# A change to a kernel

A Trainium2 kernel in Tile. Each change is traced through the code before it is run; then its result is given, and at the end why.

## The inputs

From the reference program:

~~~python
D_MODEL = 1024
BATCH = 1
SEQ = 512
DEPTH = 2
DA_HEADS = 4
DA_QK_DIM = 64
DA_V_DIM = 2 * DA_QK_DIM
DA_ROT_DIM = DA_QK_DIM // 4
ROPE_THETA = 500000.0
Q_BLOCK = 128
RET_HEADS = 4
RET_QK_DIM = 32
RET_V_DIM = 2 * RET_QK_DIM
RET_THETA = 10000.0
RET_CHUNK = 128
POOL_GROUPS = 4
POOL_DIM = 64
POOL_WINDOWS = (2, 4, 8, 16)
DA_WIDTH = DA_HEADS * DA_V_DIM
RET_WIDTH = RET_HEADS * RET_V_DIM
POOL_WIDTH = POOL_GROUPS * POOL_DIM
MIX_WIDTH = DA_WIDTH + RET_WIDTH + POOL_WIDTH
SPLIT_SIZES = (DA_HEADS * 2 * DA_QK_DIM, DA_HEADS * 2 * DA_QK_DIM, DA_WIDTH,
               RET_HEADS * RET_QK_DIM, RET_HEADS * RET_QK_DIM, RET_WIDTH, RET_WIDTH,
               POOL_WIDTH)
IN_WIDTH = 2560
D_FF = 2816
CONV_WIDTH = 3
EPS = 1e-6
N_META = 16
GRID_W = 64
GLA_HEADS = 4
GLA_DK = 64
GLA_DV = 128
GLA_KEY = GLA_HEADS * GLA_DK
GLA_VAL = GLA_HEADS * GLA_DV
GLA_RANK = 16
GLA_TAU = 16.0
CHUNK = 64
ATT_HEADS = 8
ATT_KV_HEADS = 2
HEAD_DIM = 64
ATT_Q = ATT_HEADS * HEAD_DIM
def setup_inputs(seed=0):
    out = dict(first_inputs(seed))
    for name, value in second_inputs(seed + 1).items():
        if name != "x":
            out[name + "_2"] = value
    return out
def setup_inputs(seed=0):
    import zlib
    import numpy as np
    out = dict(_drawn_inputs(seed))
    spreads = {}
    factors = {'meta_tokens_2': 3.312,
     'norm_gains_2': 4.562,
     'gla_b2_2': 5.688,
     'gla_gn_2': 8.0,
     'q_norm_2': 8.0,
     'k_norm_2': 8.0,
     'b_merge_2': 8.0,
     'final_norm_2': 2.731}
    for name, (base, spread) in spreads.items():
        noise = np.random.default_rng([zlib.crc32(name.encode()), seed]).standard_normal(out[name].shape)
        drawn = base * np.exp(spread * noise) if base else spread * noise
        out[name] = __import__('jax').numpy.asarray(drawn.astype(out[name].dtype))
    for name, factor in factors.items():
        out[name] = (out[name] * factor).astype(out[name].dtype)
    return out
~~~

## The kernel

This version passes the check below. Parts that the changes do not touch are left out, as marked.

~~~python
import math
from contextlib import ExitStack
import numpy as np
import concourse.bacc as bacc
import concourse.bass as bass
import concourse.tile as tile
from concourse import mybir
from concourse._compat import with_exitstack
from concourse.bass_utils import run_bass_kernel_spmd
F32 = mybir.dt.float32
F32R = mybir.dt.float32r
BF16 = mybir.dt.bfloat16
# ... lines 13 to 16 left out
PSUM = bass.MemoryType.PSUM
D = 1024
NX = 512
NMETA = 16
T2 = NX + NMETA
NK = 8
DFF = 2816
NF = DFF // 128
L = 2
EPS = 1e-6
LAM_INIT = [0.8 - 0.6 * math.exp(-0.3 * l) for l in range(L)]
V1 = 213
V2 = 48
SW8 = [i + 8 if i < 8 else (i - 8 if i < 16 else i) for i in range(32)]
SW16 = [(i + 16) % 32 for i in range(32)]
NSLOT = 62
FA = (1.5, 0.8), (1.5, 0.8)
FQ = 4.0, 4.0
LAG = 2
PO = ()
PR = 0
NO = 2
NR = 5
FRL = 1.5
FRN = 2.0
VG = 3
RG = 9
# ... lines 44 to 50 stand in the diff
VQ = 1
UO = ((0, 1, 2, 3),) * 3 + ((3, 2, 1, 0),)
FD = (1.3, 1.3, 1.3, 1.3, 1.3, 1.3)
MID = 4
class Net:
    def __init__(self, ctx, tc, d):
        nc = self.nc = tc.nc
        self.tc = tc
        self.d = d
        self.n = 0
        self.xp = ctx.enter_context(tc.tile_pool(name="xp", bufs=1))
        self.cp = ctx.enter_context(tc.tile_pool(name="cp", bufs=1))
        self.sp = ctx.enter_context(tc.tile_pool(name="sp", bufs=NSLOT))
        self.mp = ctx.enter_context(tc.tile_pool(name="mp", bufs=24))
        self.qp = ctx.enter_context(tc.tile_pool(name="qp", bufs=8))
        self.wp = ctx.enter_context(tc.tile_pool(name="wp", bufs=4))
        self.pstack = ctx.enter_context(ExitStack())
        self.block = 0
        self.filler = iter(())
# ... lines 70 to 75 stand in the diff
        self.xt = [self.xp.tile([128, T2], F32, name=f"xt{k}") for k in range(NK)]
        nc.scalar.dma_start(self.v1[:, : 2 * V1], d["vec1"])
        nc.gpsimd.dma_start(self.cst, d["cst"])
        nc.scalar.dma_start(self.v2, d["vec2"])
        self.pre = []
        self.ident = self.cst[:, 0:128]
        self.c1024 = self.cst[:, 128:129]
        self.c128 = self.cst[:, 129:130]
        self.hm64 = self.cst[:, 130:132]
    def begin(self, srcs, T, g):
        nc = self.nc
        ws = [self.wtiles() for _ in srcs]
        c = slice(0, T)
        xs = []
        for k in range(0, NK, 2):
            for i, ((raw, _, _), s) in enumerate(zip(ws, srcs)):
                o = 128 * k % WU
                nc.sync.dma_start(raw[128 * k // WU][:, o : o + 256], s[:, 128 * k : 128 * k + 256])
                if i == 0:
                    nc.sync.dma_start(self.xt[k][:, :NX], self.d["x"][k])
            nc.sync.dma_start(self.xt[k + 1][:, :NX], self.d["x"][k + 1])
        for k in range(NK):
            nc.gpsimd.dma_start(self.xt[k][:, NX:T2], self.d["meta"][k])
        for k in range(0, NK, 2):
            u, c2 = 128 * k // WU, slice(128 * k % WU, 128 * k % WU + 256)
            for w in ws[:1]:
                self.wsplit(*(t[u] for t in w), c2)
            xs.append(self.xsplit(k, g(k), c))
            for w in ws[1:]:
                self.wsplit(*(t[u] for t in w), c2)
            xs.append(self.xsplit(k + 1, g(k + 1), c))
        self.pre = [w[1:] for w in ws]
        for k in range(NK):
            self.sumsq(k, self.xt[k][:, c], c)
        return xs
    def nm(self, s):
        self.n += 1
        return f"{s}_{self.n}"
# ... lines 114 to 130 left out
    def P(self, name):
        return self.psP.tile([128, 2, 512], F32, tag="P", name=self.nm(name))
    def S(self, name):
        return self.psS.tile([128, 512], F32, tag="S", name=self.nm(name))
# ... lines 135 to 138 left out
    @staticmethod
    def flat(p):
        return p.rearrange("p a b -> p (a b)")[:, 256 : 256 + T2]
    def fill(self, us):
        while us > 0:
            c = next(self.filler, None)
            if c is None:
                return
            us -= c
    def need(self, *keys):
        for k in keys:
            while k not in self.got:
                if next(self.filler, None) is None and k not in self.got:
                    raise KeyError(k)
        r = [self.got.pop(k) for k in keys]
        return r if len(r) > 1 else r[0]
    def drain(self):
        for _ in self.filler:
            pass
    def table(self, f, r):
        self.nc.scalar.activation(self.small("tab")[:1, :1], r[:1, :1], f, scale=0.0)
    def wload(self, src):
        if self.pre:
            return self.pre.pop(0)
        w = []
        for c in range(0, src.shape[-1], WU):
            n = min(WU, src.shape[-1] - c)
            raw, hi, lo = (self.wtile(t) for t in ("raw", "whi", "wlo"))
            self.nc.sync.dma_start(raw[:, :n], src[:, c : c + n])
            self.wsplit(raw, hi, lo, slice(0, n))
            w.append((hi, lo))
        return tuple(zip(*w))
    def wtiles(self):
        return tuple([self.wtile(t) for _ in range(1024 // WU)] for t in ("raw", "whi", "wlo"))
    def wtile(self, n):
        return self.wp.tile([128, WU], F32 if n in ("raw", "sum") else F32R, tag=n, name=self.nm(n), bufs=WB[n])
    @staticmethod
# ... lines 176 to 183 stand in the diff
        h = self.slot(name + "h", F32R)
        l = self.slot(name + "l", F32R)
        nc.scalar.activation(h[:, :T], a, AF.Copy)
        nc.vector.tensor_tensor(out=l[:, :T], in0=a, in1=h[:, :T], op=ALU.subtract)
        return h, l
    def mm(self, *a, **k):
# ... lines 190 to 195 stand in the diff
        whole = T == NX and len(halves) == 2
        for i, (a, b) in enumerate(((wh, xh), (wh, xl), (wl, xh))):
            st, sp = first and i == 0, last and i == 2
            lh = self.wcol(a, wc, M)
            if whole:
                self.mm(ps[:M, :], lhsT=lh, rhs=b[:, :NX], start=st, stop=sp)
                continue
            for h in halves:
                c = slice(0, 256) if h == 0 else slice(256, T)
                if T == NX:
                    o = ps[:M, c]
                else:
                    o = ps[:M, 0, 256:512] if h == 0 else ps[:M, 1, 0 : T - 256]
                self.mm(o, lhsT=lh, rhs=b[:, c], start=st, stop=sp)
    def outs(self, n, T, name="g", tag=None):
        if self.block == 1:
            ps = [(tag or self.A)(name) for _ in range(n)]
            return [(p, p) for p in ps]
        ps = [self.P(name) for _ in range(n)]
        return [(p[:, 0, :], p[:, 0, :]) if T == NX else (p, self.flat(p)) for p in ps]
    def group(self, srcs, xs, T, ps, halves=((0, 1),), r=None):
        ws = [self.wload(c) for c in srcs]
        rb = None
        for hv in halves:
            for k in range(NK):
                for w, o in zip(ws, ps):
                    self.mm3(o[0], w, k * 128, xs[k], T, k == 0, k == NK - 1, halves=hv)
                if r is not None and hv is halves[-1] and k == MID:
                    rb = self.stats2(r, T)
        return rb
    def job(self, key, srcs, xs, T, evac, M=128):
        us = (6 * 0.113 if T == T2 else 3 * 0.216)
        res = []
        for i, src in enumerate(srcs):
            w = self.wload(src)
            p = self.outs(1, T, tag=self.block == 1 and self.F)[0]
            for k in range(NK):
                self.mm3(p[0], w, k * M, xs[k], T, k == 0, k == NK - 1, M)
                yield us
            res.append(evac(i, p[1]))
        self.got[key] = res[0] if len(res) == 1 else res
    def xsplit(self, k, g, c=slice(0, NX), dst=None):
        if g is None:
            return None
        nc = self.nc
        x = self.xt[k][:, c]
        h, l = dst or (self.slot("xh", F32R), self.slot("xl", F32R))
        nc.scalar.activation(h[:, c], x, AF.Copy, scale=g)
        nc.vector.scalar_tensor_tensor(out=l[:, c], in0=x, scalar=g, in1=h[:, c], op0=ALU.mult, op1=ALU.subtract)
        return h, l
    def sumsq(self, k, src, c):
        nc = self.nc
        if k == 0:
            if c.start == 0:
                self.acc = self.slot("acc")
            nc.scalar.activation(self.acc[:, c], src, AF.Square)
        else:
            sq = self.slot("sq")
            nc.scalar.activation(sq[:, c], src, AF.Square)
            nc.vector.tensor_tensor(out=self.acc[:, c], in0=self.acc[:, c], in1=sq[:, c], op=ALU.add)
    def finish(self, k, T, g):
        c = slice(0, T)
        r = self.xsplit(k, g(k), c)
        self.sumsq(k, self.xt[k][:, c], c)
        if self.forms is not None and NK // 2 <= k < NK - 1:
            self.form(k - NK // 2, T, g)
        return r
    def form(self, k, T, g):
        nc = self.nc
        a, b = slice(0, T // 2), slice(T // 2, T)
        x1, x2 = self.xt[k], self.xt[k + NK // 2]
        g1, g2 = g(k), g(k + NK // 2)
        t, u, v = self.slot("tt"), self.slot("tu"), self.slot("tv")
        stt = lambda o, i, s, j: nc.vector.scalar_tensor_tensor(
            out=o, in0=i, scalar=s, in1=j, op0=ALU.mult, op1=ALU.subtract
        )
        nc.scalar.activation(t[:, a], x1[:, a], AF.Copy, scale=g1)
        stt(u[:, a], x1[:, b], g1, t[:, a])
        stt(v[:, a], x2[:, b], g2, u[:, a])
        nc.vector.tensor_tensor(out=u[:, b], in0=v[:, a], in1=t[:, a], op=ALU.subtract)
        stt(v[:, b], x2[:, a], g2, v[:, a])
        self.forms.append((self.split(u[:, :T], "fu"), self.split(v[:, :T], "fv")))
    def compact(self, sq, blocks, col, ps, off=0, stride=1):
# ... lines 279 to 284 left out
    def rsqrt(self, ps, blocks, w, f=None, scale=None):
# ... lines 286 to 288 left out
        m0 = 4 * w
        t = self.small("rs_t")
        if meta:
            nc.gpsimd.memset(t[:, m0:n], 1.0)
        parts = [(128, blocks[0], min(blocks[-1] + 1, 4))] + ([(NMETA, 4, 5)] if meta else [])
        for p, b0, b1 in parts:
            o, i = t[:p, w * b0 : w * b1], ps[:p, w * b0 : w * b1]
            if f is not None:
# ... lines 297 to 300 left out
            if scale is None:
                nc.vector.tensor_scalar(out=o, in0=i, scalar1=EPS, scalar2=None, op0=ALU.add)
            else:
                nc.vector.tensor_scalar(out=o, in0=i, scalar1=scale, scalar2=EPS, op0=ALU.mult, op1=ALU.add)
# ... lines 305 to 309 left out
        nc.vector.tensor_scalar(
            out=y.bitcast(I32), in0=a.bitcast(I32), scalar1=-1, scalar2=0x5F3759DF, op0=ALU.mult, op1=ALU.add
# ... lines 312 to 314 left out
        nc.vector.scalar_tensor_tensor(out=b, in0=a, scalar=-10.0 / 3, in1=a, op0=ALU.add, op1=ALU.mult)
        nc.vector.scalar_tensor_tensor(out=y, in0=b, scalar=5.0, in1=y, op0=ALU.add, op1=ALU.mult)
        nc.vector.scalar_tensor_tensor(out=a, in0=y, scalar=-0.5 * 0.375**3, in1=y, op0=ALU.mult, op1=ALU.mult)
        nc.vector.tensor_tensor(out=a, in0=a, in1=t, op=ALU.mult)
        nc.vector.scalar_tensor_tensor(out=y, in0=a, scalar=1.5 * 0.375, in1=y, op0=ALU.add, op1=ALU.mult)
# ... lines 320 to 333 left out
    def bc_ps(self, T):
        return self.S("bc") if T == NX else self.flat(self.P("bc"))
    def stats(self, T):
        ps = self.S("ssq")
# ... lines 338 to 340 left out
    def stats2(self, r, T):
        rb = self.slot("rbc")
        for bl in (range(4),) if T == NX else (range(4), (4,)):
            bc = self.S("bc")
# ... lines 345 to 347 left out
            self.nc.scalar.copy(rb[:, t0 : t0 + n], bc[:, :n])
        return rb
    def mul_r(self, ps, rb, name):
        T = ps.shape[-1]
        t = self.slot(name)
        self.nc.vector.tensor_tensor(out=t[:, :T], in0=ps, in1=rb[:, :T], op=ALU.mult)
        return t
    def rope(self, t, C, Sn, mask, T, name, pool=None):
# ... lines 356 to 359 left out
        (pool or nc.vector).tensor_tensor(out=o[:, :T], in0=t[:, :T], in1=C[:, :T], op=ALU.mult)
        nc.vector.tensor_tensor(out=s[:, :T], in0=s[:, :T], in1=Sn[:, :T], op=ALU.mult)
        nc.vector.tensor_tensor(out=o[:, :T], in0=o[:, :T], in1=s[:, :T], op=ALU.add)
        return o
    def load(self, name, src, n):
        t = self.slot(name)
        self.nc.gpsimd.dma_start(t[: src.shape[0], :n], src)
# ... lines 367 to 369 left out
    def evac_y(self, m, ps, c, gcol, y=None):
# ... lines 371 to 373 left out
        nc.scalar.activation(y[:, c], ps, AF.Copy, scale=gcol(m))
        return y
    def out1(self, srcs, ks, ins, ys, gcol, next_g, tn):
        nc = self.nc
        m0 = NK - len(srcs)
        ws = [[self.wload(s) for s in src] for src in srcs]
        ps = [[self.A("oh") for _ in srcs] for _ in range(2)]
        H = (slice(0, 256), slice(256, NX))
        rb = self.slot("rbp")
        for hf in range(2):
            c = H[hf]
            bl = (2 * hf, 2 * hf + 1)
            for i in range(len(srcs)):
                for n, (wi, col, k) in enumerate(ks):
                    self.mm3(
                        ps[hf][i], ws[i][wi], col, ins[k], NX, n == 0, n == len(ks) - 1, halves=(hf,)
# ... lines 390 to 392 left out
                self.evac_y(m0 + i, ps[hf][i][:, c], c, gcol, ys[m0 + i])
            pss = self.S("ssy")
            self.compact(self.acc, bl, self.c1024, pss)
            r = self.rsqrt(pss, bl, 1)
            bc = self.S("bcy")
            self.bcast(r, bl, bc)
            nc.scalar.copy(rb[:, c], bc[:, c])
        for hf in range(2):
            c = H[hf]
            cn = slice(256, tn) if hf else c
            if hf == 0:
                xs = []
            for k in range(NK):
                nc.vector.tensor_tensor(out=ys[k][:, c], in0=ys[k][:, c], in1=rb[:, c], op=ALU.mult)
                nc.vector.tensor_tensor(out=self.xt[k][:, c], in0=self.xt[k][:, c], in1=ys[k][:, c], op=ALU.add)
                if hf == 0:
                    xs.append((self.slot("xh", F32R), self.slot("xl", F32R)))
                self.xsplit(k, next_g(k), cn, xs[k])
            for k in range(NK):
                self.sumsq(k, self.xt[k][:, cn], cn)
        return xs
    def mixer1(self, l, xs):
        nc, d = self.nc, self.d
        wi = d["w_in"]
        T = NX
# ... lines 418 to 430 left out
        ps = self.outs(3, T)
        r = self.stats(NX)
        hv = ((0, 1),) if l == 0 else ((0,), (1,))
        rb = self.group([wi[l, 0], wi[l, 1], wi[l, 4]], xs, T, ps[:3], halves=hv, r=r)
# ... lines 435 to 524 left out
        def pool_half(i, p):
# ... lines 526 to 528 left out
            cur, sh, lo = u, 1, 0
            sums = []
            for _ in range(2 * i + 2):
                lo = lo + sh
# ... lines 533 to 536 left out
                cur, sh = s, sh * 2
# ... lines 538 to 565 left out
        pend = []
# ... lines 567 to 654 left out
        def s1(h, i):
# ... lines 656 to 660 left out
            qb = slice(n - 128, n)
            st = self.small("dst")
            scs = []
            for m in range(2):
                a = slice(64 * m, 64 * m + 64)
# ... lines 666 to 670 left out
                nc.vector.reduce_max(out=st[:, m : m + 1], in_=sc[:, :n], axis=AX.X)
            return st, scs
        def sB(h, i, st, scs):
# ... lines 674 to 677 left out
            p = [self.slot("dp") for _ in range(2)]
            for m in range(2):
                nc.scalar.activation(
                    p[m][:, :n], scs[m][:, :n], AF.Exp, scale=r8[:, i : i + 1], bias=st[:, 2 + m : 3 + m],
# ... lines 682 to 687 left out
            nc.vector.scalar_tensor_tensor(
                out=p[0][:, :n], in0=p[1][:, :n], scalar=st[:, 8:9], in1=p[0][:, :n], op0=ALU.mult, op1=ALU.add
# ... lines 690 to 692 left out
        def s2(h, i, p):
            n = 128 * (i + 1)
            tr = self.S("dtr")
# ... lines 696 to 698 left out
        def sD(h, i, tr):
            n = 128 * (i + 1)
            at = self.slot("dat")
            nc.scalar.copy(at[:, :n], tr[:, :n])
            return at
        od = {}
        def s3(h, i, at):
            if i == UO[h][0]:
                od[h] = self.S("od"), self.small("dss")
            o, ss = od[h]
            c = slice(128 * i, 128 * i + 128)
            for j in range(i + 1):
                nc.tensor.matmul(
                    o[:, c], lhsT=at[:, 128 * j : 128 * j + 128], rhs=vda[j][:, 128 * h : 128 * h + 128],
                    start=j == 0, stop=j == i,
                )
        def s4(h, i):
# ... lines 716 to 721 left out
            for _ in range(2):
                nc.vector.tensor_tensor(out=ss[:, 0:4], in0=ss[:, 0:4], in1=r1, op=ALU.mult)
            rv = self.rsqrt(ss, B4, 1, scale=1.0 / 128)
# ... lines 725 to 731 left out
        def fin2(os):
            tr = self.S("dto")
            for b in B4:
                c = slice(128 * b, 128 * b + 128)
# ... lines 736 to 738 left out
            nc.scalar.activation(h[:, V], tr, AF.Copy, scale=g)
            nc.vector.scalar_tensor_tensor(
                out=l[:, V], in0=tr, scalar=g, in1=h[:, V], op0=ALU.mult, op1=ALU.subtract
# ... lines 742 to 745 left out
        def wo_group(ms, tag):
            p = self.outs(len(ms), T, "wo", tag)
            w = [self.wload(d["w_out"][l, m]) for m in ms]
            wouts[ms] = (p, w)
            for n, k in enumerate(worder[:7]):
                while len(o_da) <= k if k < 4 else k not in mixl:
                    yield 1e9
                src = o_da[k] if k < 4 else mixl[k]
                for j in range(len(ms)):
                    self.mm3(p[j][0], w[j], 128 * k, src, T, n == 0, False)
                    yield 0.65
        def tail_jobs(t):
            yield from t
            yield from wo_group((0, 1), self.F)
# ... lines 760 to 765 left out
        def step(op, n):
            if not 0 <= n < N:
                return
            if op == "A":
                st_[n] = s1(*un[n])
            elif op == "B":
                st_[n] = sB(*un[n], *st_[n])
            elif op == "C":
                st_[n] = s2(*un[n], st_[n])
            elif op == "D":
                st_[n] = sD(*un[n], st_[n])
            elif op == "E":
                s3(*un[n], st_.pop(n))
            elif op == "F":
                f = s4(*un[n])
                if f:
                    q4.append((n, f))
            elif q4 and n >= q4[0][0]:
                fin2(q4.pop(0)[1])
        for n in range(N + 5):
            if n == RG:
                ret_gate()
            for o in ORD.split():
# ... lines 789 to 792 left out
        while q4:
            fin2(q4.pop(0)[1])
        self.fill(1e8)
        for _ in wo_group((2, 3), self.A):
            pass
        ys = []
        gcol = self.c1(l, 8)
        for ms in ((0, 1), (2, 3)):
            p, w = wouts[ms]
            for j, m in enumerate(ms):
                self.mm3(p[j][0], w[j], 128 * 3, o_da[3], T, False, True)
                ys.append(self.evac_y(m, p[j][1], V, gcol))
        mix = o_da + o_ret + o_pool
        p = self.outs(2, T, "wo")
        for j, m in enumerate((4, 5)):
            w = self.wload(d["w_out"][l, m])
            for n, k in enumerate(worder):
                self.mm3(p[j][0], w, 128 * k, mix[k], T, n == 0, n == NK - 1)
# ... lines 811 to 814 left out
    def mlp1(self, l, xs, next_g, tn):
        nc, d = self.nc, self.d
        V = slice(0, NX)
# ... lines 818 to 820 left out
        acts, pend = [], []
        def conv(m):
            cs = []
            for c, u in zip((m, m + NF), pend[m]):
                o = self.slot("cc")
                nc.scalar.activation(o[:, V], u[:, 16:T2], AF.Identity, scale=w2(c), bias=cb(c))
                for s, w in ((15, w1), (14, w0)):
                    nc.vector.scalar_tensor_tensor(
                        out=o[:, V], in0=u[:, s : s + NX], scalar=w(c), in1=o[:, V], op0=ALU.mult, op1=ALU.add
# ... lines 830 to 833 left out
            acts.append(self.split(cs[1][:, V], "ca"))
        self.psum(1)
        for m in range(NF):
            if m == 0:
                p4 = self.outs(4, NX, "up")
                p2 = self.outs(2, NX, "up", self.F)
                r = self.stats(NX)
                src = [up[l, i // 2 + NF * (i % 2)] for i in range(6)]
                self.group(src[:4], xs, NX, p4, halves=((0,), (1,)))
                self.group(src[4:5], xs, NX, p2[:1])
                rb = self.group(src[5:], xs, NX, p2[1:], r=r)
            if m < 3:
                ps = (p4 + p2)[2 * m : 2 * m + 2]
            else:
                ps = self.outs(2, NX, "up")
                for i in range(2):
                    self.group([up[l, m + NF * i]], xs, NX, ps[i : i + 1])
            us = []
            for p in ps:
                u = self.slot("cu")
                nc.gpsimd.memset(u[:, 14:16], 0.0)
                nc.vector.tensor_tensor(out=u[:, 16:T2], in0=p[1], in1=rb[:, V], op=ALU.mult)
                us.append(u)
            pend.append(us)
            if m >= 2:
                conv(m - 2)
        conv(NF - 2)
        conv(NF - 1)
        ys = []
        gcol = self.c1(l, 24)
        srcs = lambda m: d["w_down"][l, m]
        for m in range(NK - 1):
            p = self.outs(1, NX, "dn")[0]
            self.down(srcs(m), acts, NX, p)
            ys.append(self.evac_y(m, p[1], V, gcol))
        return self.out1(
            [[srcs(NK - 1)]], [(0, 128 * k, k) for k in range(NF)], acts, ys, gcol, next_g, tn
        )
    def down(self, src, acts, T, p):
        n = len(acts)
        for k in range(n):
            if 128 * k % WU == 0:
                w = self.wload(src[:, 128 * k : min(128 * k + WU, 128 * n)])
# ... lines 877 to 910 stand in the diff
            for i, (a, b) in enumerate(((0, 0), (0, 1), (1, 0))):
                self.mm(
# ... lines 913 to 957 stand in the diff
            r = self.stats(T)
            for n in (3,) + (1,) * (NR - 3):
                ps = self.outs(n, T, "gu")
                o = len(done)
                last = o + n == NR
                hv = ((0,), (1,)) if n > 1 else ((0, 1),)
                rb = self.group(srcs[o : o + n], xs, T, ps, halves=hv, r=r if last else None)
                for p in ps:
                    if last:
                        done.append(p[1])
                        continue
# ... lines 969 to 1044 stand in the diff
        ps = [self.outs(1, NX, "dn")[0][0] for _ in range(2)]
        m = NK - 1
        for hf in range(2):
            c = slice(256 * hf, 256 * hf + 256)
            bl = (2 * hf, 2 * hf + 1)
            n = len(acts)
            for k in range(n):
                self.mm3(ps[hf], ws, 128 * k, acts[k], NX, k == 0, k == n - 1, halves=(hf,))
            xv = self.xt[m][:, c]
            nc.vector.scalar_tensor_tensor(out=xv, in0=ps[hf][:, c], scalar=0.5, in1=xv, op0=ALU.mult, op1=ALU.add)
            self.sumsq(m, xv, c)
            pss = self.S("ssq")
            self.compact(self.acc, bl, self.c1024, pss)
            bc = self.S("bc")
            self.bcast(self.rsqrt(pss, bl, 1), bl, bc)
            self.finals(out, bc, c)
    def finals(self, out, rb, c):
        nc = self.nc
        for k in range(NK):
            y = self.slot("fy")
            nc.vector.scalar_tensor_tensor(
                out=y[:, c], in0=self.xt[k][:, c], scalar=self.v2[:, 2 * V2 + k : 2 * V2 + k + 1],
                in1=rb[:, c], op0=ALU.mult, op1=ALU.mult,
            )
            (nc.sync if k % 2 else nc.scalar).dma_start(out[k][:, c], y[:, c])
    def mixer2(self, l, xs, next_g):
        nc, d = self.nc, self.d
        last = l == L - 1
        T = T2
        TO = NX if last else T2
        B5 = range(5)
        BO = range(4 if last else 5)
        self.psum(2)
        w2 = d["w_in2"]
        PERM = lambda b: (128, b * 128) if b < 4 else (NMETA, NX)
        ropc = self.load("ropc", d["rope_ax"][0], T)
        rops = self.load("rops", d["rope_ax"][1], T)
        ps = self.outs(2, T)
        r = self.stats(T)
        rb = self.group([w2[l, 0], w2[l, 1]], xs, T, ps, r=r)
# ... lines 1085 to 1094 left out
        def to_tok(t, blocks):
            p = self.P("tt")
# ... lines 1097 to 1101 left out
        va = [self.slot("va") for _ in range(4)]
        vam = self.slot("vam")
        def evac_t(name):
            return lambda i, p: self.mul_r(p, rb, name)
        def evac_raw(i, p):
            t = self.slot("qx")
            nc.scalar.copy(t, p)
            return t
        def evac_lr(i, p):
            lr = self.slot("lr")
            nc.vector.tensor_tensor(out=lr[:32], in0=p[:32], in1=rb[:32], op=ALU.mult)
            nc.gpsimd.memset(lr[32:33, :], 1.0)
            return lr
        def put_v(h, t):
            p = to_tok(t, B5)
            for b in range(4):
                nc.scalar.copy(va[b][:, 128 * h : 128 * h + 128], p[:, 0, 128 * b : 128 * b + 128])
            nc.scalar.copy(vam[:NMETA, 128 * h : 128 * h + 128], p[:NMETA, 1, :128])
        def gate(i, m):
            g = self.need(("g", i, m))
            nc.scalar.activation(g[:, :TO], g[:, :TO], AF.Sigmoid, bias=self.c2(l, 32 + 8 * i)(m))
            return g
        def jobs():
            for j in range(1, 4):
                yield from self.job(("q", j), [w2[l, 2 + j]], xs, T, evac_raw)
            yield from self.job("lr", [d["w_lr"][l]], xs, T, evac_lr, M=32)
            for i in range(2):
                yield from self.job(("qa", i), [w2[l, 6 + i]], xs, T, evac_t("qa"))
                yield from self.job(("ka", i), [w2[l, 8 + i]], xs, T, evac_t("ka"))
            pend = None
            for h in range(4):
                yield from self.job("tva", [w2[l, 10 + h]], xs, T, evac_t("tva"))
                if pend:
                    put_v(*pend)
                    yield 0.6
                pend = (h, self.got.pop("tva"))
            yield from self.job(("r", 0), [w2[l, 14]], xs, TO, evac_t("ra"))
            put_v(*pend)
            self.got["v"] = True
            for h in range(1, 4):
                yield from self.job(("r", h), [w2[l, 14 + h]], xs, TO, evac_t("ra"))
            for i in (1, 0):
                for m in range(NK):
                    yield from self.job(("g", i, m), [w2[l, 18 + 8 * i + m]], xs, TO, evac_t("gg"))
            for m in range(NK):
                p = self.outs(1, TO, "pb")[0]
                w = self.wload(d["w_pab"][l, m][:, 512:])
                for k in range(4):
                    self.mm3(p[0], w, 128 * k, o_b[k], TO, k == 0, k == 3)
                    yield 0.68
# ... lines 1152 to 1155 left out
        def qk_norm(t, name):
            sq = self.slot("qsq")
            nc.scalar.activation(sq, t, AF.Square)
            vs = self.S("qva")
# ... lines 1160 to 1167 left out
        def q_ready(j, t):
# ... lines 1169 to 1173 left out
            if not last:
                bc = self.S("bcm")
# ... lines 1176 to 1178 left out
        tv = self.mul_r(ps[1][1], rb, "tv")
        k_raw = self.slot("kraw")
        nc.scalar.copy(k_raw, ps[0][1])
# ... lines 1182 to 1192 left out
        mq32 = None if last else self.sq128("mq32")
        qx = {0: q_ready(0, self.need(("q", 0)))}
        p = to_tok(tv, B5)
        vb, vbm = self.slot("vb"), self.sq128("vbm")
        nc.scalar.copy(vb[:, :NX], p[:, 0, :])
        nc.scalar.copy(vbm[:NMETA, :], p[:NMETA, 1, :128])
        self.fill(FQ[l])
        kst = []
        for hf in range(2):
            a, o = slice(64 * hf, 64 * hf + 64), slice(64 - 64 * hf, 128 - 64 * hf)
            kh, kl = self.slot("kh", F32R), self.slot("kl", F32R)
            nc.scalar.activation(kh[a], kx[a], AF.Copy)
            nc.vector.tensor_tensor(out=kl[a], in0=kx[a], in1=kh[a], op=ALU.subtract)
            nc.scalar.activation(kh[o], kx[a], AF.Copy)
            nc.scalar.activation(kl[o], kl[a], AF.Copy)
# ... lines 1208 to 1210 left out
        def q_stack(q):
            res = []
            for hf in range(2):
                a, o = slice(64 * hf, 64 * hf + 64), slice(64 - 64 * hf, 128 - 64 * hf)
                s = self.slot("qst", F32R)
                nc.scalar.activation(s[a], q[a], AF.Copy)
                nc.vector.tensor_tensor(out=s[o], in0=q[a], in1=s[a], op=ALU.subtract)
                res.append(s)
            return res
        def s1(sc, terms):
            for jj, kc in ((0, slice(0, 256)), (1, slice(256, T2))):
                o = sc[:, 0, 256:512] if jj == 0 else sc[:, 1, 0 : T2 - 256]
                ops = [(q, kk) for q, hf in terms for kk in kst[hf]]
                for i, (q, kk) in enumerate(ops):
                    nc.tensor.matmul(o, lhsT=q, rhs=kk[:, kc], start=i == 0, stop=i == len(ops) - 1)
        def softmax(sc, scale, nscale):
            st = self.small("st")
            f = self.flat(sc)
            nc.vector.reduce_max(out=st[:, 0:1], in_=f, axis=AX.X)
            nc.vector.tensor_scalar(out=st[:, 1:2], in0=st[:, 0:1], scalar1=nscale, scalar2=None, op0=ALU.mult)
            p = self.slot("pp")
            nc.scalar.activation(p, f, AF.Exp, scale=scale, bias=st[:, 1:2], accum_out=st[:, 2:3])
# ... lines 1233 to 1235 left out
        def s2(sc, p):
            tr = self.S("ptr")
# ... lines 1238 to 1242 left out
            nc.scalar.copy(pt[:, :NX], tr)
            nc.scalar.copy(ptm[:NMETA, :], trm)
            return pt, ptm
        def s3(o, ptp, n=128):
            for b in range(5):
                for hf in range(2):
                    a = slice(64 * hf, 64 * hf + 64)
                    pt, ptm = ptp[hf]
                    c = slice(0, 128) if n == 128 else a
# ... lines 1252 to 1255 left out
        def evac_o(j, o):
            h, lo = self.slot("obh", F32R), self.slot("obl", F32R)
            nc.scalar.activation(h[:, :NX], o, AF.Copy)
            nc.vector.tensor_tensor(out=lo[:, :NX], in0=o, in1=h[:, :NX], op=ALU.subtract)
            o_b.append((h, lo))
# ... lines 1261 to 1266 left out
        for n in range(N + 4):
# ... lines 1268 to 1295 left out
            if 0 <= m < N:
# ... lines 1297 to 1301 left out
                elif u[2] == 1:
                    j, i, _ = u
# ... lines 1304 to 1309 left out
        if not last:
            for j in range(4):
                h, lo = o_b[j]
# ... lines 1313 to 1320 left out
        gt, ab = [], []
# ... lines 1322 to 1331 left out
        for b in B5:
            n, _ = PERM(b)
            nc.scalar.activation(ab[b][:n, :512], ab[b][:n, :512], AF.Exp, scale=-1.0)
        for b in B5:
            n, _ = PERM(b)
# ... lines 1337 to 1346 left out
        qd, kd, sm = {}, {}, {}
# ... lines 1348 to 1481 left out
        def g5(h, s, sm_):
# ... lines 1483 to 1487 left out
            parts = [(p, 0, NX)]
# ... lines 1489 to 1517 left out
        new = []
        for m in range(NK):
# ... lines 1520 to 1527 left out
            xv = self.xt[m][:, :TO]
# ... lines 1529 to 1535 left out
def tile_model(ctx: ExitStack, tc: tile.TileContext, d, out, stages=ALL):
# ... lines 1537 to 1545 left out
    first = stages[0]
# ... lines 1547 to 1553 left out
    xs = net.begin(w0[first[0]](*first[1:]), T0, g_of[first[0]](*first[1:]))
    for i, s in enumerate(stages):
# ... lines 1556 to 1564 left out
        net.next_forms = [] if nx[0] == "f2" else None
# ... lines 1566 to 1573 left out
        else:
            end = nx[0] == "end"
# ... lines 1576 to 1586 left out
def constants():
# ... lines 1588 to 1600 left out
    def table(rot, width, theta, reps):
# ... lines 1602 to 1605 left out
        C = np.ones((width, NX), f)
        S = np.zeros((width, NX), f)
# ... lines 1608 to 1629 left out
    C = np.ones((64, T2), f)
    S = np.zeros((64, T2), f)
# ... lines 1632 to 1736 left out
~~~

## The check

Each version is built for the chip and then run in the instruction-level simulator with its race detector on. The run must end, and the outputs must be finite and agree with the reference within bounds. A version can fail by a data race, a semaphore race, a deadlock, NaN or inf, wrong values, a read of memory that it has not written, or a refusal by the build. The simulator fills memory that was never written with NaN and refuses most reads of bytes that still belong to an earlier tile. Tile gives a tile its slot at its first write; tiles of one tag take their slots in the order in which the code first writes them, while other ready work may be reordered; a deadlock over slots is found when the kernel is built.

## Change 1, to the kernel above

~~~diff
--- before.py
+++ after.py
@@ -44,7 +44,9 @@
 FG = (2.5, 1.0)
 FR = 0.0
 WU = 512
-WB = {"raw": 6, "sum": 3, "whi": 9, "wlo": 9}
+WB = {"raw": 6, "sum": 5, "whi": 8, "wlo": 8}
+LEAD = 6
+USES = {"p1": ("a",), "p2": ("b",), "p6": ("s2",), "p5": ("s1",), "p7": ("s3",), "p4": ("d",), "p3": ("s4",), "g": "ab", "u": "cd"}
 ROUNDS = (8, 16, NF)
 DIRECT = (0, 3, 7, 11, 15, 18, 21)
 ORD = "f A0 B0 C1 D1 f E2 F2 G3"
@@ -70,6 +72,7 @@
         self.got = {}
         self.forms = None
         self.pinned = False
+        self.last = {}
         self.cst = self.cp.tile([128, 144], F32, name="cst")
         self.v2 = self.cp.tile([128, 2 * V2 + 8], F32, name="v2")
         self.v1 = self.slot("v1")
@@ -176,8 +179,9 @@
     def wcol(w, c, n):
         return w[c // WU][:, c % WU : c % WU + n]
     def wsplit(self, raw, hi, lo, c):
-        self.nc.scalar.activation(hi[:, c], raw[:, c], AF.Copy)
-        self.nc.vector.tensor_tensor(out=lo[:, c], in0=raw[:, c], in1=hi[:, c], op=ALU.subtract)
+        h = self.nc.scalar.activation(hi[:, c], raw[:, c], AF.Copy)
+        l = self.nc.vector.tensor_tensor(out=lo[:, c], in0=raw[:, c], in1=hi[:, c], op=ALU.subtract)
+        return h, l
     def split(self, a, name):
         nc = self.nc
         T = a.shape[-1]
@@ -190,6 +194,13 @@
         i = self.nc.tensor.matmul(*a, **k)
         if self.pinned:
             self.tc.keep_in_program_order(i)
+    def queue(self, key, i):
+        if key in self.last:
+            self.tc.add_manual_dep(
+                i.ins, self.last[key], mybir.DependencyInfo(mybir.DependencyClass.NoSync, mybir.DependencyReason.DATA),
+                reason="queue",
+            )
+        self.last[key] = i.ins.name
     def mm3(self, ps, w, wc, xs, T, first, last, M=128, halves=(0, 1)):
         wh, wl = w
         xh, xl = xs
@@ -877,34 +888,30 @@
             self.mm3(p[0], w, 128 * k % WU, acts[k], T, k == 0, k == n - 1)
     def c2(self, l, off):
         return lambda k: self.v2[:, l * V2 + off + k : l * V2 + off + k + 1]
-    def pair(self, gsrc, usrc):
+    def parts_of(self, gsrc, usrc):
         nc = self.nc
-        C = slice(0, WU)
-        raw = []
-        for src in (gsrc, usrc):
-            for h in range(2):
-                raw.append(self.wtile("raw"))
-                nc.sync.dma_start(raw[-1], src[:, WU * h : WU * h + WU])
-        a, b, c, d = raw
-        def parts(t):
+        t = {}
+        def get(n):
+            if n in t:
+                return t[n]
+            if n in "abcd":
+                h = slice(WU * (n in "bd"), WU * (n in "bd") + WU)
+                t[n] = self.wtile("raw")
+                self.queue("raw", nc.sync.dma_start(t[n], (gsrc if n in "ab" else usrc)[:, h]))
+            else:
+                i, j = {"s1": "cd", "s2": ("s1", "a"), "s3": "ac", "s4": ("b", "s2")}[n]
+                i, j = get(i), get(j)
+                t[n] = self.wtile("sum")
+                op = ALU.add if n == "s1" else ALU.subtract
+                self.queue("sum", nc.vector.tensor_tensor(out=t[n], in0=i, in1=j, op=op))
+            return t[n]
+        def parts(n):
             h, l = self.wtile("whi"), self.wtile("wlo")
-            self.wsplit(t, h, l, C)
+            ih, il = self.wsplit(get(n), h, l, slice(0, WU))
+            self.queue("whi", ih)
+            self.queue("wlo", il)
             return h, l
-        def sum_(i, j, op=ALU.subtract):
-            t = self.wtile("sum")
-            nc.vector.tensor_tensor(out=t, in0=i, in1=j, op=op)
-            return t
-        w = {"a": parts(a), "b": parts(b)}
-        s1 = sum_(c, d, ALU.add)
-        s2 = sum_(s1, a)
-        w["s2"] = parts(s2)
-        s3 = sum_(a, c)
-        w["s1"] = parts(s1)
-        s4 = sum_(b, s2)
-        w["s3"] = parts(s3)
-        w["d"] = parts(d)
-        w["s4"] = parts(s4)
-        return w
+        return parts
     def prod(self, o, w, xs, c, first):
         for k in range(NK // 2):
             l = slice(128 * k, 128 * k + 128)
@@ -913,45 +920,98 @@
                     o, lhsT=w[a][:, l], rhs=xs[k][b][:, c], start=first and k == 0 and i == 0,
                     stop=k == NK // 2 - 1 and i == 2, skip_group_check=not first,
                 )
-    def strassen(self, w, xs, T, rb, act):
+    def whole(self, i, xs, T, rb, act):
+        ps = {}
+        def one(o):
+            def go(w):
+                p = self.outs(1, T, "gu")[0]
+                w = tuple(zip(*w))
+                for k in range(NK):
+                    self.mm3(p[0], w, k * 128, xs[k], T, k == 0, k == NK - 1)
+                ps[o] = self.mul_r(p[1], rb, "f" + o)
+                if o == "u":
+                    act(i, ps["g"], ps["u"], False)
+            return go
+        return {"g": one("g"), "u": one("u")}
+    def strassen(self, i, xs, T, rb, act):
         nc = self.nc
         h = T // 2
         a, b = slice(0, h), slice(h, T)
         x1, x2 = xs[: NK // 2], xs[NK // 2 :]
         f1, f2 = zip(*self.forms)
-        pa = self.P("yx")
-        Y, X = pa[:, 0, :h], pa[:, 1, :h]
         s, u = self.slot("fg"), self.slot("fu")
         tt = lambda o, i, j, op: nc.vector.tensor_tensor(out=o, in0=i, in1=j, op=op)
-        self.prod(Y, w["a"], x1, a, True)
-        nc.scalar.copy(s[:, a], Y)
-        self.prod(X, w["b"], x2, a, True)
-        tt(s[:, a], X, s[:, a], ALU.add)
-        yield
-        self.prod(Y, w["s2"], f2, a, False)
-        nc.scalar.copy(s[:, b], Y)
-        yield
-        pz = self.P("z")
-        Z = pz[:, 0, :h]
-        self.prod(Z, w["s1"], f1, a, True)
-        self.prod(Y, w["s3"], f1, b, False)
-        nc.scalar.copy(u[:, b], Y)
-        tt(u[:, b], Z, u[:, b], ALU.add)
-        yield
-        self.prod(Y, w["d"], f2, b, False)
-        tt(u[:, b], u[:, b], rb[:, b], ALU.mult)
-        tt(u[:, a], Y, rb[:, a], ALU.mult)
-        yield
-        self.prod(Z, w["s4"], x2, b, False)
-        tt(s[:, b], Z, s[:, b], ALU.add)
-        act(s, u, True)
-        yield
+        ps = {}
+        def p1(w):
+            Y = ps["Y"] = self.P("y")[:, 0, :h]
+            self.prod(Y, w[0], x1, a, True)
+            nc.scalar.copy(s[:, a], Y)
+        def p2(w):
+            X = self.S("x")[:, :h]
+            self.prod(X, w[0], x2, a, True)
+            tt(s[:, a], X, s[:, a], ALU.add)
+        def p6(w):
+            self.prod(ps["Y"], w[0], f2, a, False)
+            nc.scalar.copy(s[:, b], ps["Y"])
+        def p5(w):
+            Z = ps["Z"] = self.P("z")[:, 0, :h]
+            self.prod(Z, w[0], f1, a, True)
+        def p7(w):
+            self.prod(ps["Y"], w[0], f1, b, False)
+            nc.scalar.copy(u[:, b], ps["Y"])
+            tt(u[:, b], ps["Z"], u[:, b], ALU.add)
+        def p4(w):
+            self.prod(ps["Y"], w[0], f2, b, False)
+            tt(u[:, b], u[:, b], rb[:, b], ALU.mult)
+            tt(u[:, a], ps["Y"], rb[:, a], ALU.mult)
+        def p3(w):
+            self.prod(ps["Z"], w[0], x2, b, False)
+            tt(s[:, b], ps["Z"], s[:, b], ALU.add)
+            act(i, s, u, True)
+        return {"p1": p1, "p2": p2, "p6": p6, "p5": p5, "p7": p7, "p4": p4, "p3": p3}
+    @staticmethod
+    def product_order(kinds):
+        LAT = 24
+        need = {"p6": ("p1",), "p5": ("p1",), "p7": ("p6", "p5"), "p4": ("p7",), "p3": ("p7",), "p2": (), "p1": ()}
+        takes, frees = {"p1", "p5", "g", "u"}, {"p4", "p3", "g", "u"}
+        left = [(m, o) for m, kd in enumerate(kinds) for o in (("p1", "p2", "p6", "p5", "p7", "p4", "p3") if kd == "7" else ("g", "u"))]
+        end, out, t = {}, [], 0
+        hold = []
+        while left:
+            first = left[0][0]
+            best = None
+            for m, o in left:
+                if m > first + 1:
+                    break
+                at = max([t] + [end[m, d] + (0 if (d, o) in (("p1", "p5"), ("p5", "p7")) else LAT) for d in need.get(o, ()) if (m, d) in end])
+                if any((m, d) not in end for d in need.get(o, ())):
+                    continue
+                if o in takes:
+                    busy = [f for f in hold if f is None or f > t]
+                    if len(busy) >= 3:
+                        if None in busy and sum(f is None for f in busy) >= 3:
+                            continue
+                        at = max(at, sorted(f for f in busy if f is not None)[len(busy) - 3])
+                if best is None or at < best[0]:
+                    best = (at, m, o)
+            at, m, o = best
+            t = at + (48 if o in ("g", "u") else 12)
+            end[m, o] = t
+            left.remove((m, o))
+            if o in takes:
+                hold = [f for f in hold if f is None or f > at]
+                hold.append(t + LAT if o in ("g", "u") else None)
+            elif o in frees:
+                hold.remove(None)
+                hold.append(t + LAT)
+            out.append((m, o))
+        return out
     def ffn2(self, l, f, xs, g, next_g, out=None):
         nc, d = self.nc, self.d
         T = NX if (l, f) == (L - 1, 1) else T2
         self.psum(2)
         gw, uw, dw = d["ffn_g"][l, f], d["ffn_u"][l, f], d["ffn_d"][l, f]
-        acts = []
+        acts = {}
         srcs = [w for m in range(NF) for w in (gw[m], uw[m])]
         done = []
         if (l, f) == (0, 0):
@@ -969,76 +1029,68 @@
                     t = self.slot("gur")
                     nc.scalar.copy(t[:, :T], p[1])
                     done.append(t[:, :T])
-        def act(s, u, scale):
+        def act(i, s, u, scale):
             if scale:
                 nc.vector.tensor_tensor(out=s[:, :T], in0=s[:, :T], in1=rb[:, :T], op=ALU.mult)
             nc.scalar.activation(s[:, :T], s[:, :T], AF.Silu)
             nc.vector.tensor_tensor(out=s[:, :T], in0=s[:, :T], in1=u[:, :T], op=ALU.mult)
-            acts.append(self.split(s[:, :T], "fa"))
-        pend = iter(())
+            acts[i] = self.split(s[:, :T], "fa")
         new = []
-        seven = lambda m: m < NF and not (m in DIRECT or done[2 * m : 2 * m + 2])
-        wp = {}
-        def ahead(m):
-            if m not in wp and seven(m):
-                wp[m] = self.pair(srcs[2 * m], srcs[2 * m + 1])
+        seven = lambda m: not (m in DIRECT or done[2 * m : 2 * m + 2])
         def forms():
             for k in range(len(self.forms), NK // 2):
                 self.form(k, T, g)
         if done:
             forms()
-        for m in range(NF):
-            ahead(m)
-            self.pinned = m > 0
-            if seven(m):
-                if seven(m + 1) and m + 1 not in ROUNDS:
-                    ahead(m + 1)
-                cur = self.strassen(wp.pop(m), xs, T, rb, act)
-                next(cur)
-                next(pend, None)
-                next(cur)
-                next(pend, None)
-                next(cur)
-                pend = cur
-            else:
+        m0 = 0
+        for m1 in ROUNDS:
+            ms = list(range(m0, m1))
+            for m in ms[: 1 if not m0 and not done else (NR + 1) // 2 if not m0 else 0]:
                 ps = done[2 * m : 2 * m + 2]
-                o = 2 * m + len(ps)
-                if m == 0 and not ps:
+                if not ps:
                     ps = self.outs(2, T, "gu")
                     r = self.stats(T)
                     rb = self.group(srcs[:2], xs, T, ps, r=r)
                     forms()
                     ps = [p[1] for p in ps]
-                for i in range(o, 2 * m + 2):
-                    if len(ps) == 2:
-                        break
+                elif len(ps) == 1:
                     p = self.outs(1, T, "gu")
-                    self.group([srcs[i]], xs, T, p)
-                    ps.append(p[0][1])
-                    for _ in pend:
-                        pass
-                act(self.mul_r(ps[0], rb, "fg"), self.mul_r(ps[1], rb, "fu"), False)
-            if m + 1 in ROUNDS:
-                for _ in pend:
-                    pass
-                o = m + 1 - len(acts)
-                fin = m == NF - 1
+                    self.group([srcs[2 * m + 1]], xs, T, p)
+                    ps = ps + [p[0][1]]
+                act(m, self.mul_r(ps[0], rb, "fg"), self.mul_r(ps[1], rb, "fu"), False)
+                ms = ms[1:]
+            self.pinned = True
+            get, w, do = {}, {}, {}
+            order = self.product_order(["7" if seven(m) else "2" for m in ms])
+            for n in range(len(order) + LEAD):
+                if n < len(order):
+                    i, o = order[n]
+                    if i not in get:
+                        get[i] = self.parts_of(srcs[2 * ms[i]], srcs[2 * ms[i] + 1])
+                    w[i, o] = [get[i](p) for p in USES[o]]
+                if n >= LEAD:
+                    i, o = order[n - LEAD]
+                    m = ms[i]
+                    if i not in do:
+                        f = self.strassen if seven(m) else self.whole
+                        do[i] = f(m - m0, xs, T, rb, act)
+                    do[i][o](w.pop((i, o)))
+            self.pinned = False
+            fin = m1 == NF
+            if fin:
+                self.forms = self.next_forms
+            dsrc = lambda i: dw[i][:, 128 * m0 : 128 * m1]
+            for i in range(NK - 1 if fin and out is not None else NK):
+                p = self.outs(1, T, "dn")[0]
+                self.down(dsrc(i), acts, T, p)
+                xv = self.xt[i][:, :T]
+                nc.vector.scalar_tensor_tensor(out=xv, in0=p[1], scalar=0.5, in1=xv, op0=ALU.mult, op1=ALU.add)
                 if fin:
-                    self.forms = self.next_forms
-                dsrc = lambda i: dw[i][:, 128 * o : 128 * m + 128]
-                for i in range(NK - 1 if fin and out is not None else NK):
-                    p = self.outs(1, T, "dn")[0]
-                    self.down(dsrc(i), acts, T, p)
-                    xv = self.xt[i][:, :T]
-                    nc.vector.scalar_tensor_tensor(
-                        out=xv, in0=p[1], scalar=0.5, in1=xv, op0=ALU.mult, op1=ALU.add
-                    )
-                    if fin:
-                        new.append(self.finish(i, T, next_g))
-                if fin and out is not None:
-                    self.ending(out, self.wload(dsrc(NK - 1)), acts)
-                acts.clear()
-        self.pinned = False
+                    new.append(self.finish(i, T, next_g))
+            if fin and out is not None:
+                self.ending(out, self.wload(dsrc(NK - 1)), acts)
+            acts.clear()
+            m0 = m1
         return new
     def ending(self, out, ws, acts):
         nc = self.nc
~~~

### Trace

1. Hunks in order.
- `WB`: "sum" 3→5, "whi"/"wlo" 9→8; new `LEAD = 6` and `USES` (product → weight parts).
- `self.last = {}`: last instruction per queue key.
- `wsplit` returns its two instructions.
- `queue`: NoSync edge between consecutive instructions of a key.
- `pair` → `parts_of`: lazy raw loads (tag "raw"), sums (tag "sum"), splits ("whi", "wlo").
- `whole` (new), `strassen` as seven closures, `product_order`: PSUM tags "P" and "S".
- `ffn2`: `acts` becomes a dict; loop over `ROUNDS`, parts made `LEAD` products ahead of use.

2. SBUF space. Each weight tile is [128, 512] of 4 bytes, 2048 B per partition. Before: 6+3+9+9 = 27 tiles. After: 6+5+8+8 = 27 tiles. No growth.

3. Is the algebra kept? Old order: Y=a·x1[a]; X=b·x2[a]; Y+=s2·f2[a]; Z=s1·f1[a]; Y+=s3·f1[b]; Y+=d·f2[b]; Z+=s4·x2[b]. `USES` maps p1→a, p2→b, p6→s2, p5→s1, p7→s3, p4→d, p3→s4, with the same operands. Sums: s1=c+d, s2=s1−a, s3=a−c, s4=b−s2, as in `pair`. `n in "abcd"` is false for "s1".."s4". `need` forces p1<p6<p7<p4 on Y. p3 calls `act(i, s, u, True)`, which reads `s[:, :T]` and `u[:, :T]`, yet `need["p3"]` is only `("p7",)`. So p2 (`s[:, a]` add) and p4 (`u[:, a]` write) must precede p3 by the tie-break. Selection is strict `at < best[0]` over `left`, where p2, p4 stand before p3. p2 always has `at = t`, the minimum, and precedes p3 in the list. p4 and p3 have identical `need` and take no slot, so equal `at`, and p4 wins. Both orderings hold.

4. `whole`: "g" and "u" have no `need`, the same `takes` logic and the same `at`, so g comes first and `ps["g"]` exists. `tuple(zip(*w))` turns [(ha,la),(hb,lb)] into ((ha,hb),(la,lb)); `wcol` picks `w[c // WU]`, columns 0–511 from a, 512–1023 from b. That matches `wload`.

5. Accumulation bits. Y = `P("y")[:, 0, :h]`, Z = `P("z")[:, 0, :h]`, X in an S tile. Each has its own bank, so each `start` clears only its own bank; the Trainium skill, "PSUM — Partial Sum Buffer", states that `first_mm` clears the whole bank, and no second group shares one here. h = 264 or 256 fits the 512 columns of `S`. The midway ScalarE reads of Y are on a tile that Tile tracks.

6. Which m go where. For (0,0), `done` has NR = 5 entries and the prelude takes `(NR + 1) // 2` = 3 m; m=2 has `done[4:6]` of length 1, and the `elif` adds `srcs[5]`. Otherwise the prelude takes m=0, which is in `DIRECT`. In later rounds the slice is empty. `acts` keys: prelude `m` with m0=0, main loop `m - m0`; round 2 gives 0..7, round 3 gives 0..5, `dsrc` spans `128*m0:128*m1`. `down` indexes `acts[k]` for k in `range(len(acts))`. Keys are complete.

7. `product_order` run for ms=1..7, kinds 7,7,2,7,7,7,2 (index i). 0p1 (t=12), 0p2 (24), 0p5 (at 24, before p6's 36), 0p6 (48); 0p7 is at 72, so 1p1 at 48 (third hold), 1p2 (72), 0p7 (84), 1p6 (at 84; 1p5 skipped with three None), 0p4 (at 108), 0p3 (132, first in list at 120), 1p5 at 144 (waits hold 144), 1p7 (156; 2g would be at 156 too, p7 is earlier in list), 2g at 168 (t=216), 1p4, 1p3, 2u, then 3p1. Can `best` stay None? Three None holds with only takers left: the first unit holds Y and needs p5; the second would hold Y and Z. The second's p5 needs its p1 and, on ties, loses to the first's p5 earlier in the list. In the run above unit 0 always had Z before unit 1 started. After 2g/2u a unit starts fresh as first and again takes Y then Z before the next p1, since p5 has no LAT after p1. With kinds 2,7 the second unit may hold Y and Z while the first is a direct one, at most two None. No crash.

8. PSUM P slots. `hold` assumes three P tiles. The pool sizes in `psum(2)` are left out. P is two banks, so three P plus two S fill the eight banks, and `outs(3, T, "gu")` in the NR block with `halves=((0,), (1,))` keeps three P tiles live at once in block 2. Program-order liveness is at most three None holds, and a g/u tile is released by `mul_r` right after its matmuls. When g is issued, at most two None remain, so its slot comes free from earlier instructions.

9. Slot cycles on "whi"/"wlo" (8). At step n the parts of order[n] are made before order[n−6] runs, so seven products' parts are live in program order. With 2g and 2u both in the window (positions 12 and 15) that is 5 + 2·2 = 9 > 8. Does that deadlock? The ninth whi waits for the slot of the oldest part, read by product n−6, whose matmuls depend on older parts, on PSUM and on `xs`, `forms`. None depend on the ninth split. Engine order matters only if the ScalarE queue blocks; Tile places an instruction when its slot frees, and other ready work is reorderable. The PE chain (`pinned`) never waits on a part more than its own. Product n−6 may wait for P freed by p4/p3 vector ops of earlier products, which are not in any `queue` chain. The "whi" chain orders only splits, in use order. The wait resolves as a shorter lead.

10. "raw" (6). Sequence: 0a, 0b, 0c, 0d (at 0p5), 1a, 1b: six. 0a last read by s3 at 0p7, 0b by s4 at 0p3, 0c at 0p7, 0d at 0p4. 1c,1d are requested at 1p6 (position 7): 0a and 0c were freed at position 6. Live: 0b,0d,1a,1b,1c,1d = 6. 0p4, 0p3 free two; 1p7 frees 1a,1c; 2g takes two: 1b,1d,2a,2b, each direct raw freed by its split. 2u: two more. Peak six, reached without excess. The freeing readers precede the new loads in the sum and split chains, so no backward wait. With kinds 2,7 the direct raws are transient and the strassen unit holds at most four; the next unit starts only once the first is finished.

11. "sum" (5). Unit 0: s1, s2 (live until s4), s3, s4; s1 is last read at its split or at s2. At 1p6, 0s2, 1s1, 1s2 are live, plus transients s3/s4: at most four. Inside five.

12. `begin` prefetch: `self.pre` is consumed by `wload`, not by `parts_of`, and the prelude still covers m=0 (or 0..2). `begin` holds up to 2 per source of whi; the source count is left out. `ending` loads 768 columns, two tiles. `forms` are built before the main loop; `self.forms = self.next_forms` is set after the last `strassen` has unzipped them. `rb` is bound before first use. `add_manual_dep(i.ins, name, ...)` follows the documented form, later instruction first.

13. Weighing. No fault is certain. The riskiest new piece is the nine-against-eight demand on "whi", closed by the fact that the oldest part's readers depend on nothing later, together with `queue` keeping first writes in use order; the second is p3 before p4, closed by the strict tie-break. A slot deadlock at build is the residual risk. The version is expected to pass.

Verdict before the run: it passes the check (chance of passing: 71 in 100).

### Result

The version read memory that it had not written, or went out of bounds.

~~~text
RuntimeError: Attempt to read data for sbuf tensor fg_2721_12549 (id: 2366) accessed memory that's potentially conflicting with
  - tv_2605_12037 (line 118, id: 2258)
~~~

## Trying a fix

The message reports a read of `fg_2721_12549` on bytes that may conflict with `tv_2605`. In `strassen`, `s = self.slot("fg")` gets its first write from `p1`'s copy into `s[:, a]`; `p2` then reads `s[:, a]` in its add. But `need` gives `p2` an empty tuple. `p1` is in `takes`, so its `at` may wait for a PSUM slot, while `p2` stays at `t`. For units 3, 4, 5 of the first round (kinds 7,7,7), after 3p3 `t` is 420 and `hold` is [None, 432, 444]: 4p5 and 5p1 get 432, 5p2 gets 420 and goes first, reading an unwritten slot. Step 3 weighed `p2` only against `p3`. The repair must put `p1` before `p2` in `product_order`, where code order is made; the other ties, `p4` before `p3` and "g" before "u", have equal `at` and hold.

~~~diff
--- before.py
+++ after.py
@@ -973,5 +973,5 @@
     def product_order(kinds):
         LAT = 24
-        need = {"p6": ("p1",), "p5": ("p1",), "p7": ("p6", "p5"), "p4": ("p7",), "p3": ("p7",), "p2": (), "p1": ()}
+        need = {"p6": ("p1",), "p5": ("p1",), "p7": ("p6", "p5"), "p4": ("p7",), "p3": ("p7",), "p2": ("p1",), "p1": ()}
         takes, frees = {"p1", "p5", "g", "u"}, {"p4", "p3", "g", "u"}
         left = [(m, o) for m, kd in enumerate(kinds) for o in (("p1", "p2", "p6", "p5", "p7", "p4", "p3") if kd == "7" else ("g", "u"))]
@@ -984,5 +984,5 @@
                 if m > first + 1:
                     break
-                at = max([t] + [end[m, d] + (0 if (d, o) in (("p1", "p5"), ("p5", "p7")) else LAT) for d in need.get(o, ()) if (m, d) in end])
+                at = max([t] + [end[m, d] + (0 if (d, o) in (("p1", "p2"), ("p1", "p5"), ("p5", "p7")) else LAT) for d in need.get(o, ()) if (m, d) in end])
                 if any((m, d) not in end for d in need.get(o, ())):
                     continue
~~~

With `p1` required, `s[:, a]` is always written before the add of `p2`. The pair ("p1", "p2") carries no LAT, so once `p1` is done `p2` is again at `t` and stays ahead of `p3`. After 3p3 the order becomes 4p5, 4p7, 5p1, 5p2, 4p4, 4p3, 5p6, 5p5, with at most three P tiles and six raw tiles. The new order could still meet a slot deadlock over "whi", or uncover a later fault; both seem less likely than a pass. Chance of passing: 82 in 100.

The patched version passed the check.

The run confirms that with `p1` required before `p2` the version passes; it was not run on a chip. The hunk that spares the pair `LAT` was not tested alone. The patch cures the fault and gives up placing `p2` while `p1` waits for a PSUM slot. `need["p3"]` still leaves `p4` and `p2` to tie-breaks, though `act` reads all of `s` and `u`; `"u"` relies on `"g"` likewise. Both places could name their writers.

## Why change 1 failed

Tile orders accesses to a tile as the code traces them, so the trace order must put the writer first. The earlier `strassen` had the copy and the add in fixed sequence, which protected them.

A chip would be harmed: `p1`'s later copy overwrites `s[:, a]`, and the product of `b` with `x2` is lost.

The trace in hindsight. Step 3 listed the orders that `need` enforces and tested `p2` and `p4` against `p3`, but never `p1` against `p2`, although both touch `s[:, a]`. Its own sentence, "p2 always has `at = t`, the minimum", was the warning.

Step 7 stopped the hand run at "2u, then 3p1", before the three consecutive seven-product units (m = 4, 5, 6). Its numbers recount correctly that far; ten more picks after 3p1 reach 5p2. With kinds 7,7,2 the third unit has no `p2`, which hid the case.

Step 13's "No fault is certain" is false: the order is fixed at trace time. The nine-against-eight "whi" demand of step 9 remains in the patched version and was no fault in that run.

To carry over. When a fixed sequence of steps is replaced by a computed order, list every tile region each step reads and check that its writer is an explicit prerequisite. Where only tie-breaks protect a pair, run the ordering through every pattern of units, including those where the writer is delayed by a resource limit.
